# A change to a kernel

A Trainium2 kernel in Tile. Each change is traced through the code before it is run; then its result is given, and at the end why.

## The inputs

From the reference program:

~~~python
D_MODEL = 1024
BATCH = 1
SEQ = 1024
DEPTH = 2
N_MIXERS = 4
DN_ALPHA = (2.0 * DEPTH) ** 0.25
DN_BETA = (8.0 * DEPTH) ** -0.25
LN_EPS = 1e-5
GDN_HEADS = 8
GDN_DK = D_MODEL // GDN_HEADS
GDN_DV = D_MODEL // GDN_HEADS
GDN_CONV = 4
GDN_CHUNK = 64
RET_HEADS = 4
RET_DK = D_MODEL // RET_HEADS
RET_DV = 2 * D_MODEL // RET_HEADS
RET_CHUNK = 128
RET_ROPE_BASE = 10000.0
GMLP_CHUNK = 128
GMLP_WIDTH = 2 * D_MODEL
GMLP_GROUPS = 8
SB_HEADS = 16
SB_DH = D_MODEL // SB_HEADS
SB_BLOCK = 128
FFN_HIDDEN = ((8 * D_MODEL // 3 + 255) // 256) * 256
FFN_CONV = 3
kernel_name = 'hybrid_interleaved_gdn_ret_gmlp_sb_trunk'
F32 = jnp.float32
_drawn_inputs = setup_inputs
def setup_inputs(seed: int = 0) -> dict:
    key = jax.random.key(seed)
    ks = jax.random.split(key, 32)
    D, F = D_MODEL, FFN_HIDDEN
    def nrm(i, shape, scale):
        return jax.random.normal(ks[i], shape, F32) * scale
    gdn_qkv = 2 * GDN_HEADS * GDN_DK + GDN_HEADS * GDN_DV
    gdn_in = gdn_qkv + GDN_HEADS * GDN_DV + 2 * GDN_HEADS
    ret_in = 2 * RET_HEADS * RET_DK + 2 * RET_HEADS * RET_DV
    a_vals = jax.random.uniform(ks[14], (GDN_HEADS,), F32, 1.0, 16.0)
    dt = jnp.exp(jax.random.uniform(ks[15], (GDN_HEADS,), F32, math.log(1e-3), math.log(1e-1)))
    return {
        'x': nrm(0, (BATCH, SEQ, D), 1.0),
        'c': nrm(1, (BATCH, D), 1.0),
        'cond_w': nrm(2, (D, D), D ** -0.5),
        'cond_b': nrm(3, (D,), 0.01),
        'ada_w': nrm(4, (DEPTH, D, 6 * D), 0.1 * D ** -0.5),
        'ada_b': nrm(5, (DEPTH, 6 * D), 0.01),
        'ln_g': 1.0 + nrm(6, (DEPTH, 2, D), 0.02),
        'ln_b': nrm(7, (DEPTH, 2, D), 0.02),
        'ffn_up': nrm(8, (DEPTH, D, 2 * F), D ** -0.5),
        'ffn_conv_w': nrm(9, (DEPTH, FFN_CONV, F), FFN_CONV ** -0.5),
        'ffn_conv_b': nrm(10, (DEPTH, F), 0.01),
        'ffn_down': nrm(11, (DEPTH, F, D), DN_BETA * F ** -0.5),
        'gdn_w_in': nrm(12, (D, gdn_in), D ** -0.5),
        'gdn_conv_w': nrm(13, (GDN_CONV, gdn_qkv), GDN_CONV ** -0.5),
        'gdn_a_log': jnp.log(a_vals),
        'gdn_dt_bias': dt + jnp.log(-jnp.expm1(-dt)),
        'gdn_norm_w': 1.0 + nrm(16, (GDN_DV,), 0.02),
        'gdn_w_out': nrm(17, (GDN_HEADS * GDN_DV, D), DN_BETA * (GDN_HEADS * GDN_DV) ** -0.5),
        'ret_w_in': nrm(18, (D, ret_in), D ** -0.5),
        'ret_w_out': nrm(19, (RET_HEADS * RET_DV, D), DN_BETA * (RET_HEADS * RET_DV) ** -0.5),
        'gmlp_w_in': nrm(20, (D, 2 * GMLP_WIDTH), D ** -0.5),
        'gmlp_ln_g': 1.0 + nrm(21, (GMLP_WIDTH,), 0.02),
        'gmlp_ln_b': nrm(22, (GMLP_WIDTH,), 0.02),
        'gmlp_w_s': nrm(23, (GMLP_GROUPS, GMLP_CHUNK, GMLP_CHUNK), GMLP_CHUNK ** -0.5),
        'gmlp_b_s': 1.0 + nrm(24, (GMLP_GROUPS, GMLP_CHUNK), 0.01),
        'gmlp_w_out': nrm(25, (GMLP_WIDTH, D), DN_BETA * GMLP_WIDTH ** -0.5),
        'sb_w_in': nrm(26, (D, 3 * D), D ** -0.5),
        'sb_w_out': nrm(27, (D, D), DN_BETA * D ** -0.5),
    }
def setup_inputs(seed=0):
    import zlib
    import numpy as np
    out = dict(_drawn_inputs(seed))
    spreads = {}
    factors = {'cond_b': 32.393, 'ada_b': 4.77, 'ffn_conv_b': 8.0, 'gdn_norm_w': 22.961}
    for name, (base, spread) in spreads.items():
        noise = np.random.default_rng([zlib.crc32(name.encode()), seed]).standard_normal(out[name].shape)
        drawn = base * np.exp(spread * noise) if base else spread * noise
        out[name] = __import__('jax').numpy.asarray(drawn.astype(out[name].dtype))
    for name, factor in factors.items():
        out[name] = (out[name] * factor).astype(out[name].dtype)
    return out
~~~

## The kernel

This version passes the check below. Parts that the changes do not touch are left out, as marked.

~~~python
import math
from contextlib import ExitStack, nullcontext
import numpy as np
import concourse.bass as bass
from concourse import mybir
from concourse._compat import with_exitstack
F32 = mybir.dt.float32
F32R = mybir.dt.float32r
AF = mybir.ActivationFunctionType
ALU = mybir.AluOpType
AX = mybir.AxisListType
P = 128
D = 1024
S = 1024
KT = D // P
HALF = 512
NCH = S // P
GH = 8
RH = 4
F = 2816
NF = F // P
HP = 3000
ABLK = ("11", "12", "22", "S1", "S2", "S3", "S4")
ALPHA = 4.0 ** 0.25
BAL = {"r11": 0, "r12": 0, "r22": 0, "rS1": 0, "rS2": 0, "rS3": 0, "rS4": 0, "rw21": 0, "rwT1": 0, "rwT2": 0, "rwT3": 0, "rwT4": 0, "rn": 0, "rh": 1, "011": 0, "012": 0, "022": 0, "0S1": 0, "0S2": 0, "0S3": 0, "0S4": 0, "0w21": 0, "0wT1": 0, "0wT2": 0, "0wT3": 0, "0wT4": 0, "0n": 1, "0h": 0, "f11": 0, "f12": 0, "f22": 0, "fS1": 0, "fS2": 0, "fS3": 0, "fS4": 0, "fw21": 0, "fwT1": 0, "fwT2": 0, "fwT3": 0, "fwT4": 0, "fn": 1, "fh": 0, "gw": 99, "gh": 0, "gn": 3, "b1": 0, "b2": 0, "b3": 0, "b4": 0, "bT": 0, "ba": 0, "rw11": 0, "rw22": 0, "0w11": 0, "0w22": 0, "fw11": 0, "fw22": 0}
LN_EPS = 1e-5
@with_exitstack
def trunk_kernel(ctx: ExitStack, tc, A):
    nc = tc.nc
    pe, act, dve, pool, sp = nc.tensor, nc.scalar, nc.vector, nc.gpsimd, nc.sync
    cp = ctx.enter_context(tc.tile_pool(name="cp", bufs=1))
    sb = ctx.enter_context(tc.tile_pool(name="sb", bufs=1))
    ps = ctx.enter_context(tc.tile_pool(name="ps", bufs=4, space=bass.MemoryType.PSUM))
    dr = ctx.enter_context(tc.tile_pool(name="dr", bufs=1, space=bass.MemoryType.DRAM))
    BUFS = {"hTa": 8, "hTb": 8, "qkv": 20, "aux": 4, "auh": 8, "lane": 4, "cv": 4, "ada": 1,
            "wr": 2, "wh": 2, "wl": 2, "t2": 3, "sm": 14, "sm2": 6, "st": 8, "s8": 6, "S": 6, "qx": 3, "fs": 1, "xT": 2}
    def tl(tag, shape, dt=F32, name=None):
        return sb.tile(shape, dt, tag=tag, name=name or tag, bufs=BUFS[tag])
    def two(tag, dt=F32, name=None):
        if tag in ("qkv", "auh"):
            return tl(tag, [P, HALF], dt, name), tl(tag, [P, HALF], dt, name)
        t = tl(tag, [P, 2, HALF], dt, name)
        return t[:, 0], t[:, 1]
    def ct(name, shape, dt=F32):
        return cp.tile(shape, dt, tag=name, name=name)
    def acc_tile():
        return ps.tile([P, HALF], F32, tag="acc", name="acc", bufs=4)
    def mm_tile():
        return ps.tile([P, HALF], F32, tag="mm", name="mm", bufs=2)
    def sc_tile():
        return ps.tile([P, HALF], F32, tag="sc", name="sc", bufs=2)
    def acc4():
        return [acc_tile(), acc_tile(), acc_tile(), acc_tile()]
    def bc(ap, n):
        return ap.unsqueeze(2).to_broadcast([ap.shape[0], ap.shape[1], n])
    def bm(ap, n):
        return ap.unsqueeze(1).to_broadcast([ap.shape[0], n, ap.shape[1]])
    def v4(ap):
        return ap.rearrange("p (c f) -> p c f", f=P)
    def flat(ap):
        return ap.rearrange("p a b -> p (a b)")
    def hs(half):
        return slice(half * HALF, (half + 1) * HALF)
    xs = [dr.tile([S, D], F32, tag=f"xs{i}", name=f"xs{i}") for i in range(3)]
    oTd = [dr.tile([GH, P, S], F32, tag="oTd0", name="oTd0")]
    def split(dst_h, dst_l, src, eng=dve):
        anchor["sp"] = act.activation(dst_h, src, AF.Copy)
        eng.tensor_tensor(dst_l, src, dst_h, ALU.subtract)
    anchor = {}
    def after(key):
        return tc.issue_after(anchor[key].ins) if key in anchor else nullcontext()
    def kn(ap):
        return ap.rearrange("p (k n) -> p k n", n=P)
    def load_w(src, tags=("wh", "wl"), raw="wr", eng=dve):
        wr = tl(raw, [P, D])
        anchor["w"] = sp.dma_start(wr, src)
        wh = tl(tags[0], [P, D], F32R, name="wh")
        wl = tl(tags[1], [P, D], F32R, name="wl")
        split(wh, wl, wr, eng)
        return kn(wh), kn(wl)
    def mm3(acc, w, k, hl, first, last, mm=pe.matmul):
        wh, wl = w
        mm(acc, wl[:, k], hl[0], start=first, stop=False)
        mm(acc, wh[:, k], hl[1], start=False, stop=False)
        mm(acc, wh[:, k], hl[0], start=False, stop=last)
    bg, pend = [], []
    bg_ps = [None]
    bg_tag = ["wr"]
    def bg_step(tile=mm_tile):
        bg_ps[0] = tile
        for p in pend:
            p[0] -= 1
        while pend and (pend[0][0] <= 0 or not bg):
            pend.pop(0)[1]()
            if not bg:
                break
        if bg:
            nxt = bg.pop(0)()
            if nxt:
                pend.append(list(nxt))
    rowq, rowp = [], []
    def row_step():
        if rowp:
            rowp.pop()()
        if rowq:
            nxt = rowq.pop(0)()
            if nxt:
                rowp.append(nxt[1])
    def gemm_feat(src, hT_, step=True):
        w = load_w(src)
        accs = [acc_tile() for _ in hT_]
        for a, ht in zip(accs, hT_):
            for k in range(KT):
                mm3(a, w, k, ht[k], k == 0, k == KT - 1)
        if step:
            bg_step(acc_tile)
        return accs
    cT = ct("cT", [P, KT])
    sp.dma_start(cT, A["cT"])
    dtb = ct("dtb", [P, GH])
    sp.dma_start(dtb, A["gdn_dt_bias"].to_broadcast([P, GH]))
    nea = ct("nea", [P, GH])
    sp.dma_start(nea, A["gdn_a_log"].to_broadcast([P, GH]))
    act.activation(nea, nea, AF.Exp)
    dve.tensor_scalar(nea, nea, -1.0, None, ALU.mult)
    ones = ct("ones", [P, P])
    pool.memset(ones, 1.0)
    mhalf = ct("mhalf", [P, NCH])
    pool.memset(mhalf, -0.5)
    phalf = ct("phalf", [P, NCH])
    pool.memset(phalf, 0.5)
    def col_sum(a, n, tile):
        pt = tile()
        for j in range(n):
            pe.matmul(pt[:, j:j + 1], a[:, j * P:(j + 1) * P], ones[:, 0:1], start=True, stop=True)
        return pt
    def by_cols(banks, w, v, k):
        for j, bank in enumerate(banks):
            pe.matmul(bank[:, 0:1], w[:, j * P:(j + 1) * P], v[:, k:k + 1], start=(k == 0), stop=(k == KT - 1))
    NV = 5
    a0 = tl("wr", [P, NV * P], name="mva")
    cbank = [acc_tile() for _ in range(KT - NV)]
    for k in range(KT):
        w = tl("hTa", [P, D], name="mvw")
        for hf in range(2):
            sp.dma_start(w[:, hs(hf)], A["cond_w"][k * P:(k + 1) * P, hs(hf)])
        wv = w[:, 0:NV * P]
        if k == 0:
            dve.tensor_scalar(a0, wv, cT[:, 0:1], None, ALU.mult)
        else:
            dve.scalar_tensor_tensor(a0, wv, cT[:, k:k + 1], a0, ALU.mult, ALU.add)
        by_cols(cbank, w[:, NV * P:], cT, k)
    vc = ct("vc", [P, VC["n"]])
    sp.dma_start(vc, A["vcols"])
    cst = ct("cst", [P, 3 * P])
    sp.dma_start(cst, A["cst"])
    ident, m_incl, m_low = [cst[:, i * P:(i + 1) * P] for i in range(3)]
    def vcol(name):
        a, n = VC[name]
        return vc[:, a:a + n]
    pt = col_sum(a0, NV, mm_tile)
    e = ct("e", [P, KT])
    for j, bank in enumerate(cbank):
        dve.tensor_add(e[:, NV + j:NV + 1 + j], bank[:, 0:1], vcol("cond_b")[:, NV + j:NV + 1 + j])
    dve.tensor_add(e[:, 0:NV], pt[:, 0:NV], vcol("cond_b")[:, 0:NV])
    act.activation(e, e, AF.Silu)
# ... lines 167 to 169 left out
    def bias_cols(i, j):
        return ada_b[:, i * 48 + j * 8:i * 48 + j * 8 + 8]
    def row_load(src, key=None, eng=sp, tag="auh"):
        t = two(tag, F32, "rowb")
        with after(key):
            for hf in range(2):
                eng.dma_start(t[hf], src[:, hs(hf)].to_broadcast([P, HALF]))
        return t
    def bg_ada(i, j, kind):
        box = {}
        def unit(nh, kp):
            wr = tl(bg_tag[0], [P, 2, HALF], name="mvw")
            c0 = j * D + nh * HALF
            sp.dma_start(wr, A["ada_w"][i, kp * 256:(kp + 1) * 256, c0:c0 + HALF].rearrange("(a p) n -> p a n", p=P))
            return 2 if bg_tag[0] == "xT" else 1, lambda: work(nh, kp, wr)
        def work(nh, kp, wr):
            if kp == 0:
                box["a"] = tl("ada", [P, HALF])
            a = box["a"]
            for kk in range(2):
                k = kp * 2 + kk
                if k == 0:
                    dve.tensor_scalar(a, wr[:, 0], e[:, 0:1], None, ALU.mult)
                else:
                    dve.scalar_tensor_tensor(a, wr[:, kk], e[:, k:k + 1], a, ALU.mult, ALU.add)
            if kp < KT // 2 - 1:
                return
            if kind == "col":
                if nh == 0:
                    vecs[i, j] = ct(f"v{i}{j}", [P, KT])
                gs = slice(4 * nh, 4 * nh + 4)
                v, b = vecs[i, j][:, gs], bias_cols(i, j)[:, gs]
                tp, pt = bg_ps[0](), tl("sm2", [P, 4], name="cs")
                for g in range(4):
                    pe.transpose(tp[:, g * P:(g + 1) * P], a[:, g * P:(g + 1) * P], ident)
                for g in range(4):
                    act.activation(a[:, g * P:(g + 1) * P], tp[:, g * P:(g + 1) * P], AF.Copy, accum_out=pt[:, g:g + 1])
# ... lines 207 to 210 left out
            else:
# ... lines 212 to 214 left out
                pt = bg_ps[0]()
                pe.matmul(pt, ones, a, start=True, stop=True)
                dve.scalar_tensor_tensor(g, pt, 1.0, g, ALU.add, ALU.add)
        for nh in range(2):
            for kp in range(KT // 2):
                bg.append(lambda nh=nh, kp=kp: unit(nh, kp))
    def fold(i, which, ln_idx):
        sh, sc = vecs[i, 3 * which], vecs[i, 1 + 3 * which]
        g = ln_gc[:, ln_idx * 8:ln_idx * 8 + 8]
        b = ln_bc[:, ln_idx * 8:ln_idx * 8 + 8]
        scale = ct(f"fs{i}{which}", [P, KT])
        shift = ct(f"fh{i}{which}", [P, KT])
        dve.tensor_mul(scale, sc, g)
        dve.tensor_mul(shift, sc, b)
        dve.tensor_add(shift, shift, sh)
        return scale, shift
    def build_one(tag, xts, scale, shift, f, eng=dve):
        pt = mm_tile()
        for t in range(4):
            pe.transpose(pt[:, t * P:(t + 1) * P], xts[t][:, f * P:(f + 1) * P], ident)
        tmp = tl("t2", [P, HALF])
        act.activation(tmp, pt, AF.Identity, bias=shift[:, f:f + 1], scale=scale[:, f:f + 1])
        ht = two(tag, F32R, "hT")
        split(ht[0], ht[1], tmp, eng)
        return ht
    def build_hT(tag, xts, scale, shift, fr=range(KT)):
        return [build_one(tag, xts, scale, shift, f) for f in fr]
    def load_row(src, half, t, key=None, tag="lane"):
        xt = tl(tag, [P, D], name="xt")
        r0 = half * HALF + t * P
        with after(key), after("w" if key is None else None):
            sp.dma_start(xt, src[r0:r0 + P, :])
        return xt
    def mma(acc, t, a, w, first, last, mm):
        sl = slice(t * P, (t + 1) * P)
        mm(acc, a[1][:, sl], w[0], start=first, stop=False)
        mm(acc, a[0][:, sl], w[1], start=False, stop=False)
        mm(acc, a[0][:, sl], w[0], start=False, stop=last)
    def normalize(xt, mv, on_act):
        if on_act:
            dve.scalar_tensor_tensor(mv[:, 2:3], mv[:, 0:1], -1.0, mv[:, 3:4], ALU.mult, ALU.mult)
            act.activation(xt, xt, AF.Identity, bias=mv[:, 2:3], scale=mv[:, 3:4])
        else:
            dve.tensor_scalar(xt, xt, mv[:, 0:1], mv[:, 3:4], ALU.subtract, ALU.mult)
    def proj_ln(half, nk, get_hl, wsrc, xsrc, G, key=None, final=None, hooks=(), per=2, tag="lane", done=None, then=()):
# ... lines 260 to 266 left out
        stats = [tl("st", [P, 2, 6]) for _ in range(4)]
        def mmt(acc, t, hl, w, kk, first, last):
            sl = slice(t * P, (t + 1) * P)
            wh, wl = w
            ns = slice(kk * 4, kk * 4 + 4)
            pe.matmul(acc, hl[1][:, sl], wh[:, ns], start=first, stop=False)
            pe.matmul(acc, hl[0][:, sl], wl[:, ns], start=False, stop=False)
            pe.matmul(acc, hl[0][:, sl], wh[:, ns], start=False, stop=last)
# ... lines 275 to 327 left out
    def ln_store(half, t, xts, dst, key):
        r0 = half * HALF + t * P
        anchor[key] = act.dma_start(dst[r0:r0 + P, :], xts[t])
    def gain_rows(n, key, tag="auh"):
        return [row_load(A[nm][n:n + 1, :], key, sp, tag) for nm in ("ln_g", "ln_b")]
    xg = [dr.tile([S, D], F32, tag=f"xg{i}", name=f"xg{i}") for i in range(3)]
    def bg_gain(n, src, dst, tag="lane"):
        gb = []
        def unit(c, r):
            if r == 0:
                gb[:] = [tl("auh", [P, HALF], name="gb") for _ in range(2)]
                with after("wi") if tag == "xT" else nullcontext():
                    for t, nm in zip(gb, ("ln_g", "ln_b")):
                        sp.dma_start(t, A[nm][n:n + 1, hs(c)].to_broadcast([P, HALF]))
            x = tl(tag, [P, HALF], name="xg")
            rs = slice(r * P, r * P + P)
            with after("wi") if tag == "xT" else nullcontext():
                sp.dma_start(x, src[rs, hs(c)])
            if r == 7:
                return gain(x, rs, c)
            return 1, lambda: gain(x, rs, c)
        def gain(x, rs, c):
            pool.tensor_tensor(x, x, gb[0], ALU.mult)
            pool.tensor_tensor(x, x, gb[1], ALU.add)
            (sp if tag == "lane" else pool).dma_start(dst[rs, hs(c)], x)
# ... lines 353 to 355 left out
    def ln_hooks(half, xts, tag, vecs2, out, dst, key, npool=0):
        def build(f):
            out.append(build_one(tag, xts, *vecs2(), f, pool if f < npool else dve))
        return ([lambda f=f: build(f) for f in range(KT)]
                + [lambda t=t: ln_store(half, t, xts, dst, key) for t in range(4)])
    def build_T(B, xts, scale, shift, tags):
# ... lines 362 to 365 left out
        def put(nm, k, src, eng=dve):
            t = two(tags[nm], F32R, nm)
            split(t[0], t[1], src, eng)
            B[nm][k] = t
        def load(f, tag):
            pt = mm_tile()
            for t in range(4):
                pe.transpose(pt[:, t * P:(t + 1) * P], xts[t][:, f * P:(f + 1) * P], ident)
            tmp = tl(tag, [P, HALF], name="bt")
            act.activation(tmp, pt, AF.Identity, bias=shift[:, f:f + 1], scale=scale[:, f:f + 1])
            return tmp
# ... lines 377 to 382 left out
        one = tl("S", [P, P], F32R, name="one")
        act.activation(one, ident, AF.Copy)
        def whole(b, k):
            pt = mm_tile()
            for i, x in enumerate(B[b][k]):
                pe.matmul(pt, one, x, start=(i == 0), stop=(i == 1))
            return pt
        def rest():
            for k in range(4):
                t1, b22 = raw[k]
                x11 = whole("11", k)
                dve.tensor_sub(b22, b22, t1)
                put("T3", k, b22, pool if BAL["b3"] & 1 << k else dve)
                dve.tensor_add(b22, b22, x11)
                put("T2", k, b22, pool if BAL["bT"] & 1 << k else dve)
                dve.tensor_sub(t1, t1, x11)
                put("T1", k, t1, pool if BAL["b1"] & 1 << k else dve)
                dve.tensor_sub(b22, whole("21", k), b22)
                put("T4", k, b22)
# ... lines 402 to 414 left out
        act.activation(oh, acc, AF.Copy, scale=w[:, 3:4])
# ... lines 416 to 421 left out
    def ssq_tile(ti, tr):
        o = feats[ti]
        r = ssq[ti] = ct(f"ssq{ti}", [P, NCH])
        for half in range(2):
# ... lines 426 to 430 left out
            for c in range(4):
                n = half * 4 + c
                cs = slice(c * P, (c + 1) * P)
                act.activation(sq[:, cs], pt[:, cs], AF.Square, accum_out=r[:, n:n + 1])
        if ti < GH:
            dve.tensor_scalar(r, r, 1e-6, 1e-6 * P, ALU.add, ALU.mult)
        else:
            dve.tensor_scalar(r, r, 1e-6, None, ALU.add)
    sc1 = ct("v01", [P, KT])
    sh1 = ct("v00", [P, KT])
    hT = [[], []]
    first = [None, GH, GH + 1, 0]
    ws = []
    accs = [None, None]
    mw = {}
    raw1 = []
    AB = 4 * GH
    def load_first(n):
        ti = first[n]
        raw1.append(tl("hTa", [P, KT * AB if ti is None else D], name="wr"))
        sp.dma_start(raw1[n], A["gdn_wab"] if ti is None else A["gdn_wqkv"][ti])
    def split_first(n):
        if first[n] is None:
            w = tl("wh", [P, KT * AB], F32R, name="wab")
            act.activation(w, raw1[n], AF.Copy)
            wv, rv = [t.rearrange("p (k n) -> p k n", n=AB) for t in (w, raw1[n])]
            dve.tensor_tensor(wv[:, :, AB // 2:], rv[:, :, AB // 2:], wv[:, :, AB // 2:], ALU.subtract)
            ws.append(wv)
            return
        tags = ("wh", "wl") if n == 1 else ("aux", "aux")
        w = [tl(tags[0], [P, D], F32R, name="wh"), tl(tags[1], [P, D], F32R, name="wl")]
        split(w[0], w[1], raw1[n])
        ws.append((kn(w[0]), kn(w[1])))
    def mod_loads(g):
        w = mw[g] = [tl("hTb" if g < 2 else "qkv", [P, HALF] if g > 1 else [P, 2, HALF], name="mvw") for _ in range(4 if g < 2 else 8)]
        for j, t in enumerate(w):
            sp.dma_start(t, A["ada0"][g][:, 2 * j:2 * j + 2] if g < 2 else A["ada0"][g][:, j])
    def mod_mul(g):
        w = mw[g]
        n = 3 * P if g == 0 else HALF
        a = tl("t2", [P, HALF], name="mva")[:, 0:n]
        bank = sc_tile() if g == 0 else None
        for k in range(KT):
            wk = w[k // 2][:, k % 2] if g < 2 else w[k]
            if k == 0:
                dve.tensor_scalar(a, wk[:, 0:n], e[:, 0:1], None, ALU.mult)
            else:
                dve.scalar_tensor_tensor(a, wk[:, 0:n], e[:, k:k + 1], a, ALU.mult, ALU.add)
            if g == 0:
                by_cols([bank], wk[:, n:], e, k)
        return a, bank
    def mod_sum(g, a, bank):
        c0 = 2 * g
        c = slice(c0, c0 + 2)
        if g == 0:
            pt = col_sum(a, 3, sc_tile)
            dve.tensor_add(sh1[:, 1:2], bank[:, 0:1], bias_cols(0, 0)[:, 1:2])
            dve.tensor_add(sh1[:, 0:1], pt[:, 2:3], bias_cols(0, 0)[:, 0:1])
        else:
            pt = col_sum(a, 4, mm_tile)
            dve.tensor_add(sh1[:, c], pt[:, 2:4], bias_cols(0, 0)[:, c])
        dve.scalar_tensor_tensor(sc1[:, c], pt[:, 0:2], 1.0, bias_cols(0, 1)[:, c], ALU.add, ALU.add)
    def mod_cols(g):
        mod_sum(g, *mod_mul(g))
    xT = {}
    def turn(half, f):
        pt = mm_tile()
        for t in range(4):
            pe.transpose(pt[:, t * P:(t + 1) * P], xt[half][t][f // 4][:, f % 4 * P:(f % 4 + 1) * P], ident)
        return pt
    def hold(half, fs):
        for f in fs:
            if half == 0 and f > 3:
                if f % 2 == 0:
                    xT["w"] = tl("wr", [P, 2, HALF], name="xT")
                t = xT["w"][:, f % 2]
            else:
                t = tl("auh" if half else "xT", [P, HALF], name="xT")
            act.activation(t, turn(half, f), AF.Copy)
            xT[half, f] = t
    def first_h(half, f):
        src = xT[half, f] if (half, f) in xT else turn(half, f)
        tmp = tl("t2", [P, HALF])
        act.activation(tmp, src, AF.Identity, bias=sh1[:, f:f + 1], scale=sc1[:, f:f + 1])
        ht = two(("hTa", "hTb")[half], F32R, "hT")
        split(ht[0], ht[1], tmp)
        hT[half].append(ht)
    def first_mm(half, f, n):
        if accs[half] is None:
            accs[half] = [sc_tile(), sc_tile()] if half else acc4()
        acc, ht, last = accs[half][n], hT[half][f], f == KT - 1
        if n:
            mm3(acc, ws[n], f, ht, f == 0, last)
        else:
            pe.matmul(acc[0:AB], ws[0][:, f], ht[0], start=(f == 0), stop=False)
            pe.matmul(acc[0:AB], ws[0][:, f], ht[1], start=False, stop=last)
    def first_k(half, f):
        first_h(half, f)
        for n in range(2 if half else 4):
            first_mm(half, f, n)
    xt = [[tl("lane", [P, 2, HALF], name="xt") for _ in range(4)], [[None, None] for _ in range(4)]]
    xt[0] = [(t[:, 0], t[:, 1]) for t in xt[0]]
    def load_x(half, c):
        for t in range(4):
            if half:
                xt[1][t][c] = tl("auh", [P, HALF], name="xt")
            r0 = half * HALF + t * P
            sp.dma_start(xt[half][t][c], xin[r0:r0 + P, hs(c)])
    mod_loads(0)
    load_x(0, 0)
    for n in range(4):
        load_first(n)
    mod_loads(1)
    load_x(0, 1)
    m0 = mod_mul(0)
    split_first(0)
    hold(0, range(2, 4))
    for f in range(2):
        xT[0, f] = turn(0, f)
    mod_sum(0, *m0)
    for f in range(2):
        first_h(0, f)
        split_first(1 + f)
        for k in range(f + 1):
            first_mm(0, k, 1 + f)
        if f:
            first_mm(0, 1, 1)
        first_mm(0, f, 0)
    split_first(3)
    for f in range(2):
        first_mm(0, f, 3)
    mod_cols(1)
    hold(0, range(4, 8))
    mod_loads(2)
    load_x(1, 0)
    first_k(0, 2)
    first_k(0, 3)
    mod_cols(2)
    hold(1, range(4))
    mod_loads(3)
    load_x(1, 1)
    first_k(0, 4)
    first_k(0, 5)
    mod_cols(3)
    for f in range(4):
        first_k(1, f)
    first_k(0, 6)
    first_k(0, 7)
    for f in range(4, 8):
        first_k(1, f)
    abh = []
    prevs = {}
    def first_out(n, half, acc):
        ti = first[n]
        if ti is None:
            t = tl("cv", [P, 516], name="ab")
            act.activation(t[0:AB, 0:HALF], acc[0:AB], AF.Copy)
            abh.append(t)
            return
        if half == 0:
            feats[ti] = two("qkv", F32, "qkv")
        prevs[ti] = conv_half(ti, acc, half, feats[ti], prevs.get(ti))
    for half in range(2):
        for n, acc in enumerate(accs[half]):
            first_out(n, half, acc)
    m_lowr = ct("m_lowr", [P, P], F32R)
    act.activation(m_lowr, m_low, AF.Copy)
    def c64(name, dt=F32):
        return ct(name, [P, NCH, GH], dt)
    U, DT, R, St = {}, {}, {}, {}
    cj, ir = {}, {}
    RTX = {}
    clk = [0.0]
    pin = [None]
    events = {}
    def pq(inst, cost):
        if pin[0] is not None:
            tc.add_manual_dep(inst.ins, pin[0].name,
                              mybir.DependencyInfo(mybir.DependencyClass.NoSync, mybir.DependencyReason.DATA),
                              reason="issue order")
        pin[0] = inst.ins
        clk[0] += cost
    COST = {32: 0.067, 64: 0.119, 128: 0.224, HALF: 0.229}
    def pm(out, lhsT, rhs, start=True, stop=True, cost=None):
        pq(pe.matmul(out, lhsT, rhs, start=start, stop=stop), cost or COST[out.shape[-1]])
    def ptr(out, src):
        pq(pe.transpose(out, src, ident), 0.109)
    def after_ev(*names):
        return ("ev", names)
    def emit(name, lat=0.0):
        events[name] = clk[0] + lat
    def run(todo):
        pin[0] = None
        live_streams = [[pr, g, 0.0, None] for pr, g in todo]
        while live_streams:
            best = None
            nxt = None
            for s in live_streams:
                if s[3] is not None:
                    if callable(s[3]):
                        if s[3]():
                            s[3], s[2] = None, clk[0]
                    elif all(n in events for n in s[3]):
                        s[2], s[3] = max(events[n] for n in s[3]), None
                if s[3] is not None:
                    continue
                if s[2] <= clk[0] + 1e-9:
                    if best is None or s[0] < best[0]:
                        best = s
                elif nxt is None or s[2] < nxt:
                    nxt = s[2]
            if best is None:
                assert nxt is not None, [(s[1].__name__, s[1].gi_frame.f_lineno, s[3], free) for s in live_streams]
                clk[0] = nxt
                continue
            r = next(best[1], "end")
            if r == "end":
                live_streams.remove(best)
            elif isinstance(r, list):
                live_streams += [[pr, g, clk[0], None] for pr, g in r]
            elif isinstance(r, tuple):
                best[3] = r[1]
            elif callable(r):
                best[3] = r
            else:
                best[2] = clk[0] + r
    def fx(ti, n):
        return feats[ti][n // 4][:, n % 4 * P:(n % 4 + 1) * P]
    def q4s(q4):
        return slice(q4 * 4, (q4 + 1) * 4)
    free = {"qkv": 20 - 2 * (len(first) - 1), "lane": 4, "aux": 0, "auh": 8, "t2": 3, "xT": 2}
    def take(tag, n):
        while free[tag] < n:
            yield lambda: free[tag] >= n
        free[tag] -= n
    def give(tag, n):
        free[tag] += n
# ... lines 668 to 671 left out
    def gates():
        for q4 in range(2):
            pt = mm_tile()
            for c in range(4):
                pq(pe.transpose(pt[:, c * P:c * P + AB], abh[q4][0:AB, c * P:(c + 1) * P], ident[0:AB, 0:AB]), 0.109)
            pv = v4(pt)
            cs = slice(q4 * 4, (q4 + 1) * 4)
# ... lines 679 to 696 left out
        pt = mm_tile()
        for j, m in enumerate((m_incl, m_low, ones)):
            pm(pt[:, j * 64:(j + 1) * 64], m, flat(g64))
        act.activation(eg.rearrange("p a c h -> p (a c h)"), pt[:, 0:192], AF.Exp)
        dve.tensor_scalar(negc, egc, -1.0, None, ALU.mult)
    Ld = dr.tile([GH, P, S], F32, tag="Ld", name="Ld")
    mneg = ct("mneg", [P, P])
    dve.tensor_scalar(mneg, m_incl, 1e30, -1e30, ALU.mult, ALU.add)
    def decay(h):
        home = "auh" if h > 3 else "t2"
        for q4 in range(2):
# ... lines 708 to 712 left out
            pt = acc_tile() if h > 3 else sc_tile()
            pm(pt, m_lowr, gm[1], start=True, stop=False)
            pm(pt, m_lowr, gm[0], start=False, stop=True)
            dve.tensor_tensor(U[h][:, q4s(q4)], v4(pt), bm(mneg, 4), ALU.add)
            give(home, 2)
    def t_decay(p):
        yield after_ev(("g",), ("DD", p - 1), ("T", p // 2 - 1))
        for h in pairs[p]:
            yield from take("aux", 1)
            U[h] = tl("aux", [P, NCH, P], name="U")
            yield from decay(h)
        yield LAT["mm"]
        for h in pairs[p]:
            act.activation(flat(U[h]), flat(U[h]), AF.Exp)
            sp.dma_start(Ld[h], flat(U[h]))
        emit(("DD", p), LAT["exp"])
    def t_path(g):
        heads = quads[g]
        X = None
        if g:
            yield after_ev(*[("Sh", h) for h in quads[g - 1]])
        for hh, h in enumerate(heads):
# ... lines 735 to 759 left out
            if X is None:
                yield from take("lane", 1)
                X = tl("lane", [P, 32, 32], name="X")
# ... lines 763 to 768 left out
        Y = tl("lane", [P, 32, 32], name="Y")
        dve.transpose(flat(Y), flat(X))
        T = tl("lane", [P, 32, 32], name="T")
# ... lines 772 to 782 left out
        RX = tl("lane", [P, 32, 32], name="RX")
        dve.transpose(flat(RX), flat(T))
        TP = tl("lane", [P, 32, 32], name="TP")
        act.activation(TP, T.rearrange("p i j -> p j i"), AF.Copy)
        TX = tl("lane", [P, 32, 32], name="TX")
# ... lines 788 to 791 left out
    def rx(h, n):
        return R[h][n // 4][:, n % 4 * P:n % 4 * P + P]
    def dx_(h, n):
        return DT[h, n // 4][:, n % 4 * P:n % 4 * P + P]
    def t_chain(p):
# ... lines 797 to 804 left out
        RX, TX = RTX[p // 2]
        cx = p % 2 * 16
        yield from take("lane", 1)
        def block(out, src):
            if p % 2:
                dve.tensor_copy(out, src)
            else:
                act.activation(out, src, AF.Copy)
# ... lines 813 to 916 left out
        tiles = two(home, F32, "DT")
# ... lines 918 to 930 left out
    def vrx(h, n):
        return fx(2 * GH + h, n)
# ... lines 933 to 996 left out
        pt = acc_tile()
        for c in range(4):
            ptr(pt[:, c * P:(c + 1) * P], o[:, c])
        act.activation(d, v4(pt), AF.Copy, scale=norm_w)
# ... lines 1001 to 1009 left out
    zd = dr.tile([GH, P, S], F32, tag="zd", name="zd")
    def ssq_late(ti):
        yield LAT["ssq"]
        ssq_tile(ti, ptr)
        if ti in away:
            give("xT", 1)
            emit(("st", ti))
        else:
            emit(("f", ti), 1.0)
    qd = dr.tile([3 * GH, P, S], F32, tag="qd", name="qd")
    away = []
    def load_q(p):
        for h in pairs[p]:
            yield after_ev(("st", h), ("T0", p), ("T0", p - 1))
            yield from take("lane", 1)
            feats[h] = two("lane", F32, "q")
            for half in range(2):
                sp.dma_start(feats[h][half], qd[h, :, hs(half)])
            emit(("f", h), LAT["ld"])
    def filler(items):
        wnext = []
        def fetch(i):
            parked = set()
            for j, (kind, ti) in enumerate(items):
                if kind == "s":
                    parked.add(ti)
                elif kind == "h" or (kind == "c" and ti in parked):
                    continue
                if j >= i:
                    wnext.append(load_w(A["gdn_wz" if kind == "z" else "gdn_wqkv"][ti]))
                    return
        for i, (kind, ti) in enumerate(items):
# ... lines 1042 to 1096 left out
    LAT = {"kk": 4.4, "v": 6.0, "exp": 3.2, "ld": 6.0, "g1": 12.0, "gm": 3.2, "mm": 2.2, "T": 6.0, "X": 11.0, "fs": 5.3, "T0": 10, "t1": 3.4, "t2": 3.3, "t3": 3.0, "D": 2.7, "s1": 1.4, "s2": 1.3, "s3": 1.6, "tail": 14.0, "ssq": 9.3, "fv": 4.0}
# ... lines 1098 to 1100 left out
    K, V = GH, 2 * GH
# ... lines 1102 to 1128 left out
    def out_hl(raws):
        done = {}
        def get(half, k):
            hl = done.pop((half, k), None)
            if hl is None:
                hl = two("hTb", F32R, "hl")
                split(hl[0], hl[1], raws[k][half])
                if len(raws) == GH:
                    done[half, k] = hl
            return hl
        return get
    def c_of(q, a, b):
        if b is None:
            return a
        dve.tensor_tensor(b, a, b, ALU.add)
        return b
    wpre, wnext_up, far = {}, [], [False]
    def preload():
        while wnext_up:
            u = wnext_up.pop(0)
            wpre[u.offset] = load_w(u, *([("hTb", "hTb")] if far[0] else []))
    def strassen(hT0, xts, scale, shift, items, tags=("hTb", "hTb", "qkv", "qkv", "aux"), direct=False, late=()):
        B = {"11": hT0[:4], "21": hT0[4:]}
        nblk = [0]
        nacc = [0]
        def mm_on(*a, **kw):
            return pe.matmul(*a, skip_group_check=True, **kw)
        held = {}
        def side(n, s):
            out = []
            for u in items[n][:2]:
                w = held.pop(u.offset, None) or wpre.pop(u.offset, None) or load_w(u, *([(tags[0], tags[0])] if n and not s and far[0] else []))
                if n == 0 and s == 0:
                    held[u.offset] = w
                X = acc_tile()
                for i, b in enumerate((("11", "21"), ("12", "22"))[s]):
                    for k in range(4):
                        mm3(X, w, k + 4 * i, B[b][k], i == 0 and k == 0, i == 1 and k == 3)
                out.append(X)
            return out
        ahead, sinks = {}, {}
        for n in (1, 0):
            X = side(n, 0)
# ... lines 1172 to 1184 left out
        def block(src):
            n = nblk[0]
            nblk[0] += 1
            t = tl(("wh", "wl")[n % 2], [P, 2, HALF], F32R, name="wb")
            split(t[:, 0], t[:, 1], src)
            return kn(t[:, 0]), kn(t[:, 1])
        def prod(src, b, onto=None, w=None):
            w = w or block(src)
            if onto is None:
                nacc[0] += 1
                acc = (acc_tile, acc_tile, sc_tile)[nacc[0] % 3]()
            else:
                acc = onto
            for k in range(4):
                mm3(acc, w, k, B[b][k], onto is None and k == 0, k == 3, mm_on if onto is not None else pe.matmul)
            return acc
        def psub(x, y, op=ALU.subtract):
            t = mm_tile()
            dve.tensor_tensor(t, x, y, op)
            return t
        def drain(n):
            for _ in range(min(n, len(late))):
                late.pop(0)()
        def wino(n, sink):
# ... lines 1209 to 1214 left out
            def copy_of(X, tag="cv"):
                t = tl(tag, [P, 516] if tag == "cv" else [P, HALF], name="pc")[:, 0:HALF]
                act.activation(t, X, AF.Copy)
                return t
            X = prod(a11, "11")
# ... lines 1220 to 1223 left out
            Z = prod(s1, "T1")
# ... lines 1225 to 1247 left out
        for n in range(2):
# ... lines 1249 to 1253 left out
            X = side(n, 1)
# ... lines 1255 to 1273 left out
    def ablk_of(src, tag="cv"):
        def ablk(nm, j):
            raw = tl(tag, [P, 516 if tag == "cv" else HALF], name="ar")[:, 0:HALF]
            anchor["w"] = anchor["a"] = sp.dma_start(raw, src[j, ABLK.index(nm)])
            return raw
        return ablk
    def proj_gen(nj, ablk, wsrc, slots, xsrc, G, final, ln_next, tag, ltags, dst, key, mm=pe.matmul, gate=None):
# ... lines 1281 to 1286 left out
        C, X, R = {}, {}, {}
        def keep(which, j):
            t = slots[which]
            if t == "qkv":
                return tl(t, [P, HALF], name="Bw")
            if j % 2 == 0:
                box[which] = tl(t, [P, 2, HALF], name="Bw")
            return box[which][:, j % 2]
        src = {"11": "11", "21": "21", "T1": "12", "T2": "22", "T3": "11", "T4": "21"}
        def load_b(bn, j):
            if bn not in src:
                return
            if bn == "11":
                t = C[j] = keep("c", j)
            elif bn == "T2":
                t = X[j] = keep("x", j)
            else:
                t = R[bn, j] = tl("qkv", [P, HALF], name="Br")
            m = src[bn]
            anchor["w"] = sp.dma_start(t, wsrc[(m[1] == "2") * 1, j][:, hs((m[0] == "2") * 1)])
# ... lines 1307 to 1349 left out
        def xh(half, t, nh):
            x = xts[half][t]
            return x[nh] if isinstance(x, tuple) else x[:, hs(nh)]
        def finish(half, t, nh, c):
            dve.tensor_tensor(c, c, G[nh], ALU.mult)
            xv = xh(half, t, nh)
            dve.scalar_tensor_tensor(xv, xv, ALPHA, c, ALU.mult, ALU.add)
            dve.bn_stats(stats[half][t][:, nh], xv)
# ... lines 1358 to 1378 left out
        def f1(t, acc):
            act.activation(p1[t], acc, AF.Copy)
        def f2(t, acc):
            if gate:
                c = tl("qkv", [P, HALF], name="c")
                dve.tensor_add(c, acc, p1[t])
                c11.append(c)
                return
            dve.tensor_add(p1[t], acc, p1[t])
            later.append(lambda: finish(0, t, 0, p1[t]))
            later.append(lambda: norm(0, t))
        def f5(t, acc):
            act.activation(p5[t], acc, AF.Copy)
        def f6(t, acc):
            u2.append(tl("cv", [P, 516], name="u2")[:, 0:HALF])
            if gate:
                dve.tensor_add(u2[t], acc, p1[t])
            else:
                act.activation(u2[t], acc, AF.Copy)
        def f3(t, acc):
            dve.tensor_add(u2[t], acc, u2[t])
            later.append(lambda: finish(0, t, 1, u2[t]))
            if gate:
                later.append(lambda: norm(0, t))
        def f7(t, acc):
            act.activation(u2[t], acc, AF.Copy)
            later.append(lambda: dve.tensor_add(p5[t], u2[t], p5[t]))
            if gate:
                later.append(lambda: dve.tensor_add(p5[t], p5[t], p1[t]))
            later.append(lambda: finish(1, t, 1, p5[t]))
        def f4(t, acc):
            if gate:
                dve.tensor_add(acc, acc, p1[t])
            finish(1, t, 0, acc)
            norm(1, t)
# ... lines 1414 to 1420 left out
        def mm_on(*args, **kw):
            return pe.matmul(*args, skip_group_check=True, **kw)
        def pm_on(*args, **kw):
            pq(mm_on(*args, **kw), 0.216)
# ... lines 1425 to 1500 left out
    def proj_st(g):
        while True:
            try:
                next(g)
            except StopIteration as e:
                return e.value
    def layer_tail(i, mix, wout, xsrc, x_mid, x_out, ln_next, final):
# ... lines 1508 to 1533 left out
        ad = dr.tile([NF // 2, 7, P, HALF], F32, tag=f"ad{i}", name=f"ad{i}")
# ... lines 1535 to 1538 left out
            def gate_start():
                g.extend(tl("lane", [P, D], name="g") for _ in range(2))
                def gate(q, a, b):
                    dst = g[q // 2][:, hs(q % 2)]
                    if b is None:
                        act.activation(dst, a, AF.Copy)
                    else:
                        dve.tensor_tensor(dst, a, b, ALU.add)
                return gate
# ... lines 1548 to 1561 left out
            def conv():
                for q in (1, 3, 0, 2) if fp == 0 else range(4):
                    if fp < 2:
                        late.append(lambda q=q: conv_q(q))
                    else:
                        conv_q(q)
            def store(nm, q):
                sp.dma_start(ad[fp, ABLK.index(nm)], o[q])
# ... lines 1570 to 1584 left out
                            def one(d=d, x=x, y=y, op=op, nm=nm):
                                (dve if fp == 0 else pool).tensor_tensor(o[d], o[x], o[y], op)
                                store(nm, d)
# ... lines 1588 to 1596 left out
        slots = {"c": "hTa", "x": "qkv"}
# ... lines 1598 to 1604 left out
        pt = mm_tile()
# ... lines 1606 to 1613 left out
    def next0():
        if not fbox:
            while bg or pend:
                bg_step()
            fbox["f"] = fold(1, 0, 1)
        return fbox["f"]
# ... lines 1620 to 1627 left out
    def trig(h, j):
        key = j or ("q", h)
        if key not in cs:
            cs[key] = [two("auh", F32, "trig") for _ in range(2)]
            for i, t in enumerate(cs[key]):
                for hf in range(2):
                    sp.dma_start(t[hf], (A["trig"][i] if j else A["trigq"][h, i])[:, hs(hf)])
        return cs[key]
    qd = dr.tile([2, RH, 2, P, S], F32, tag="qd", name="qd")
    gd = dr.tile([16, P, S], F32, tag="gd", name="gd")
    od = dr.tile([8, 7, P, HALF], F32, tag="od", name="od")
# ... lines 1639 to 1660 left out
    def gate_item(u):
        def start():
            def sink(q, a, b):
                c = c_of(q, a, b) if b is not None else tl("cv", [P, 516], name="sg")[:, 0:HALF]
                act.activation(c, a if b is None else c, AF.Silu)
                act.dma_start(gd[u + q // 2][:, hs(q % 2)], c)
            return sink
        return A["ret_wg"][u], A["ret_wg"][u + 1], start, None
# ... lines 1669 to 1672 left out
    B = strassen(h0, xts, sc_r, sh_r, [gate_item(0), gate_item(2)] + mixed, ("hTa", "aux", "qkv", "qkv", "hTa"), True)
# ... lines 1674 to 1727 left out
    def core(h):
# ... lines 1729 to 1770 left out
        emit(("core", h))
    def ret_back(h, n, po):
        st = tl("st", [P, 2, 6], name="rst")
        dve.bn_stats(st[:, 0], po)
# ... lines 1775 to 1780 left out
        on = tl("t2", [P, HALF], name="on")
        dve.tensor_scalar(on, po, mv[:, 0:1], mv[:, 3:4], ALU.subtract, ALU.mult)
        s4 = slice(n % 4 * P, (n % 4 + 1) * P)
        def pair_view(t):
            return t.rearrange("p (j a f) -> p a j f", a=2, f=P)
        def blk(nm):
            return od[2 * h:2 * h + 2, ABLK.index(nm), :, s4].rearrange("j p t -> p j t")
# ... lines 1788 to 1795 left out
        pt = mm_tile()
# ... lines 1797 to 1812 left out
    def load_qk(h, j):
        out = []
        for hf in range(2):
            t = two(("aux", "auh")[j], F32, "qk")
            for d in range(2):
                sp.dma_start(t[d], qd[j, h, d][:, hs(hf)])
            out.append(t)
        return out
    RL = {"v": 2.57, "q": 5.9, "f": 3.35, "p": 0.55, "c": 2.75, "b": 3.21, "o": 4.42}
    va = [[] for _ in range(RH)]
    def ret_fill():
        for h in range(RH):
            for half in range(2):
                yield from ret_v(h, half)
        while bg or pend:
            bg_step()
        for r in mix[0]:
            if r == "P2":
                return
            yield r
    def start_out():
        slots = {"c": "hTb", "x": "hTb"}
        mix.append(proj_gen(8, ablk_of(od, "qkv"), A["ret_wout"], slots, xg[0], rows[1, 2], None,
                            lambda: mix[1], "hTa", ("qkv", "hTb", 4, 4, "r"), xs[2], ("mid", 1), pm, lambda j: after_ev(("ob", j // 2))))
        assert next(mix[0]) == "ops"
# ... lines 1838 to 1863 left out
_PARTS = [("cond_b", 8), ("ada_b", 96), ("ln_g", 32), ("ln_b", 32), ("gdn_conv", 96), ("norm_w", 1),
          ("ffn_conv0", 3 * NF), ("ffn_conv1", 3 * NF), ("ffn_convb0", NF), ("ffn_convb1", NF), ("zeta", RH)]
VC = {}
# ... lines 1867 to 1871 left out
def _units(w):
    k, n = w.shape
    return w.reshape(k // P, P, n // P, P).transpose(2, 1, 0, 3).reshape(n // P, P, (k // P) * P)
def _kunits(w):
    k, n = w.shape
    return w.reshape(k // 256, 2, P, n // HALF, HALF).transpose(3, 0, 2, 1, 4).reshape(n // HALF, k // 256, P, 1024)
def _cols(v):
    return v.reshape(-1, P).T
def _constants():
# ... lines 1881 to 1895 left out
    c["trigq"] = (tr[None] * np.tile(xi, (1, S // P))[:, None, None, :]).astype(f)
# ... lines 1897 to 1935 left out
def kernel(**inputs):
# ... lines 1937 to 1941 left out
    for name, a in _layout({k: np.asarray(v) for k, v in inputs.items()}).items():
        a = np.ascontiguousarray(a)
        arrays[f"in_{name}"] = a
        A[name] = nc.dram_tensor(f"in_{name}", a.shape, mybir.dt.from_np(a.dtype), kind="ExternalInput").ap()
    A["out"] = nc.dram_tensor("out_0_dram", (S, D), F32, kind="ExternalOutput").ap()
# ... lines 1947 to 1951 left out
~~~

## The check

Each version is built for the chip and then run in the instruction-level simulator with its race detector on. The run must end, and the outputs must be finite and agree with the reference within bounds. A version can fail by a data race, a semaphore race, a deadlock, NaN or inf, wrong values, a read of memory that it has not written, or a refusal by the build. The simulator fills memory that was never written with NaN and refuses most reads of bytes that still belong to an earlier tile. Tile gives a tile its slot at its first write; tiles of one tag take their slots in the order in which the code first writes them, while other ready work may be reordered; a deadlock over slots is found when the kernel is built.

## Change 1, to the kernel above

~~~diff
--- before.py
+++ after.py
@@ -129,14 +129,25 @@
     pool.memset(mhalf, -0.5)
     phalf = ct("phalf", [P, NCH])
     pool.memset(phalf, 0.5)
+    clk = [0.0]
+    pin = [None]
+    def pq(inst, cost):
+        if pin[0] is not None:
+            tc.add_manual_dep(inst.ins, pin[0].name,
+                              mybir.DependencyInfo(mybir.DependencyClass.NoSync, mybir.DependencyReason.DATA),
+                              reason="issue order")
+        pin[0] = inst.ins
+        clk[0] += cost
+    def po(out, lhsT, rhs, start, stop):
+        pq(pe.matmul(out, lhsT, rhs, start=start, stop=stop), 0.0)
     def col_sum(a, n, tile):
         pt = tile()
         for j in range(n):
-            pe.matmul(pt[:, j:j + 1], a[:, j * P:(j + 1) * P], ones[:, 0:1], start=True, stop=True)
+            po(pt[:, j:j + 1], a[:, j * P:(j + 1) * P], ones[:, 0:1], True, True)
         return pt
     def by_cols(banks, w, v, k):
         for j, bank in enumerate(banks):
-            pe.matmul(bank[:, 0:1], w[:, j * P:(j + 1) * P], v[:, k:k + 1], start=(k == 0), stop=(k == KT - 1))
+            po(bank[:, 0:1], w[:, j * P:(j + 1) * P], v[:, k:k + 1], k == 0, k == KT - 1)
     NV = 5
     a0 = tl("wr", [P, NV * P], name="mva")
     cbank = [acc_tile() for _ in range(KT - NV)]
@@ -440,14 +451,14 @@
     sh1 = ct("v00", [P, KT])
     hT = [[], []]
     first = [None, GH, GH + 1, 0]
-    ws = []
+    ws = {}
     accs = [None, None]
     mw = {}
-    raw1 = []
+    raw1 = {}
     AB = 4 * GH
     def load_first(n):
         ti = first[n]
-        raw1.append(tl("hTa", [P, KT * AB if ti is None else D], name="wr"))
+        raw1[n] = tl("hTa", [P, KT * AB if ti is None else D], name="wr")
         sp.dma_start(raw1[n], A["gdn_wab"] if ti is None else A["gdn_wqkv"][ti])
     def split_first(n):
         if first[n] is None:
@@ -455,12 +466,12 @@
             act.activation(w, raw1[n], AF.Copy)
             wv, rv = [t.rearrange("p (k n) -> p k n", n=AB) for t in (w, raw1[n])]
             dve.tensor_tensor(wv[:, :, AB // 2:], rv[:, :, AB // 2:], wv[:, :, AB // 2:], ALU.subtract)
-            ws.append(wv)
+            ws[n] = wv
             return
         tags = ("wh", "wl") if n == 1 else ("aux", "aux")
         w = [tl(tags[0], [P, D], F32R, name="wh"), tl(tags[1], [P, D], F32R, name="wl")]
         split(w[0], w[1], raw1[n])
-        ws.append((kn(w[0]), kn(w[1])))
+        ws[n] = (kn(w[0]), kn(w[1]))
     def mod_loads(g):
         w = mw[g] = [tl("hTb" if g < 2 else "qkv", [P, HALF] if g > 1 else [P, 2, HALF], name="mvw") for _ in range(4 if g < 2 else 8)]
         for j, t in enumerate(w):
@@ -496,7 +507,7 @@
     def turn(half, f):
         pt = mm_tile()
         for t in range(4):
-            pe.transpose(pt[:, t * P:(t + 1) * P], xt[half][t][f // 4][:, f % 4 * P:(f % 4 + 1) * P], ident)
+            pq(pe.transpose(pt[:, t * P:(t + 1) * P], xt[half][t][f // 4][:, f % 4 * P:(f % 4 + 1) * P], ident), 0.0)
         return pt
     def hold(half, fs):
         for f in fs:
@@ -520,10 +531,10 @@
             accs[half] = [sc_tile(), sc_tile()] if half else acc4()
         acc, ht, last = accs[half][n], hT[half][f], f == KT - 1
         if n:
-            mm3(acc, ws[n], f, ht, f == 0, last)
+            mm3(acc, ws[n], f, ht, f == 0, last, po)
         else:
-            pe.matmul(acc[0:AB], ws[0][:, f], ht[0], start=(f == 0), stop=False)
-            pe.matmul(acc[0:AB], ws[0][:, f], ht[1], start=False, stop=last)
+            po(acc[0:AB], ws[0][:, f], ht[0], f == 0, False)
+            po(acc[0:AB], ws[0][:, f], ht[1], False, last)
     def first_k(half, f):
         first_h(half, f)
         for n in range(2 if half else 4):
@@ -537,47 +548,57 @@
             r0 = half * HALF + t * P
             sp.dma_start(xt[half][t][c], xin[r0:r0 + P, hs(c)])
     mod_loads(0)
+    load_first(1)
     load_x(0, 0)
-    for n in range(4):
-        load_first(n)
+    load_first(0)
+    load_first(2)
+    load_first(3)
     mod_loads(1)
+    load_x(1, 0)
+    mod_loads(2)
     load_x(0, 1)
+    mod_loads(3)
     m0 = mod_mul(0)
     split_first(0)
-    hold(0, range(2, 4))
+    split_first(1)
     for f in range(2):
         xT[0, f] = turn(0, f)
     mod_sum(0, *m0)
     for f in range(2):
         first_h(0, f)
-        split_first(1 + f)
-        for k in range(f + 1):
-            first_mm(0, k, 1 + f)
-        if f:
-            first_mm(0, 1, 1)
-        first_mm(0, f, 0)
-    split_first(3)
-    for f in range(2):
-        first_mm(0, f, 3)
-    mod_cols(1)
-    hold(0, range(4, 8))
-    mod_loads(2)
-    load_x(1, 0)
+        for n in range(2):
+            first_mm(0, f, n)
+    anchor["h"] = anchor["sp"]
+    for n in (2, 3):
+        with after("h"):
+            split_first(n)
+        for f in range(2):
+            first_mm(0, f, n)
+    hold(0, range(2, 4))
+    m1 = mod_mul(1)
+    hold(1, range(2))
+    mod_sum(1, *m1)
+    first_k(1, 0)
+    first_k(1, 1)
     first_k(0, 2)
     first_k(0, 3)
-    mod_cols(2)
-    hold(1, range(4))
-    mod_loads(3)
+    hold(1, range(2, 4))
     load_x(1, 1)
+    m2 = mod_mul(2)
+    first_k(1, 2)
+    hold(0, range(4, 8))
+    mod_sum(2, *m2)
+    first_k(1, 3)
     first_k(0, 4)
     first_k(0, 5)
-    mod_cols(3)
-    for f in range(4):
-        first_k(1, f)
-    first_k(0, 6)
-    first_k(0, 7)
-    for f in range(4, 8):
-        first_k(1, f)
+    m3 = mod_mul(3)
+    first_k(1, 4)
+    mod_sum(3, *m3)
+    first_k(1, 5)
+    for half in range(2):
+        for f in (6, 7):
+            first_k(half, f)
+    pin[0] = None
     abh = []
     prevs = {}
     def first_out(n, half, acc):
@@ -600,16 +621,7 @@
     U, DT, R, St = {}, {}, {}, {}
     cj, ir = {}, {}
     RTX = {}
-    clk = [0.0]
-    pin = [None]
     events = {}
-    def pq(inst, cost):
-        if pin[0] is not None:
-            tc.add_manual_dep(inst.ins, pin[0].name,
-                              mybir.DependencyInfo(mybir.DependencyClass.NoSync, mybir.DependencyReason.DATA),
-                              reason="issue order")
-        pin[0] = inst.ins
-        clk[0] += cost
     COST = {32: 0.067, 64: 0.119, 128: 0.224, HALF: 0.229}
     def pm(out, lhsT, rhs, start=True, stop=True, cost=None):
         pq(pe.matmul(out, lhsT, rhs, start=start, stop=stop), cost or COST[out.shape[-1]])
~~~

### Trace

1. The hunks in order.
 - `clk`, `pin` and `pq` move up. A new `po` wraps `pe.matmul` in `pq`, and `col_sum` and `by_cols` use it (PSUM tags `acc`, `sc`, `mm`).
 - `ws` and `raw1` become dicts keyed by n.
 - `turn` pins its transposes (`mm`).
 - `first_mm` goes through `po`.
 - The schedule is rewritten: load order (tags `hTb`, `hTa`, `lane`, `auh`, `qkv`), order of `split_first`, `hold`, `mod_mul`, `mod_sum`, `first_k`, a new anchor `"h"`, and `pin[0] = None` at the end.
 - The old definitions of `clk`, `pin` and `pq` are removed lower down.

2. Names and signatures. `mm3` calls `mm(acc, wl[:, k], hl[0], start=first, stop=False)`; `po(out, lhsT, rhs, start, stop)` accepts those keywords. `col_sum` passes `True, True` positionally, and `by_cols` passes `k == 0, k == KT - 1`. `pq` needs `tc`, `mybir`, `pin` and `clk`, all defined before the first `by_cols`. `po` is also a parameter of `ret_back`, which only shadows it locally. Each added cost is 0.0, so `clk[0]` is still 0.0 where the later streams start. `run` sets `pin[0] = None` anyway.

3. Dict keys. `load_first` is called for 1, 0, 2, 3, and `split_first` for 0, 1, then 2, 3. Each `raw1[n]` exists before its split. `ws[0]` and `ws[1]` exist before the `for n in range(2)` matmuls, and `ws[2]`, `ws[3]` are each written just ahead of their own. A list would have broken on `load_first(1)` first; the dict closes that.

4. Does the pinned PE order create a cycle? Each edge goes from a PE instruction to the one before it in code order. A cycle would need some tile's first write to wait on a release whose reader comes later in code. So the question becomes whether live tiles fit the slots of each tag in code order; steps 5 to 8 count this.

5. PSUM. `cbank` holds 3 of 4 `acc` until the three `dve.tensor_add`s into `e`; `col_sum(a0, NV, mm_tile)` holds one `mm` until the next add.
 - `mod_mul(0)` takes one `sc`. `turn(0, 0)` and `turn(0, 1)` take both `mm`. `mod_sum(0)` takes the second `sc`, not an `mm`, so nothing waits on the held turns. Both `sc` end inside `mod_sum(0)`.
 - `first_h(0, 0)` and `first_h(0, 1)` read the turns and free both `mm` before `hold(0, range(2, 4))` asks for one.
 - `accs[0]` takes 4 `acc`. `accs[1]` takes 2 `sc` at `first_k(1, 0)`. After that only `mm` is requested (`turn`, and `mod_sum` with g > 0), each drained at once. The banks total 4 + 2 + 2 = 8.

6. `hTa` and `hTb`.
 - `hTa`: 8 `mvw` tiles are released by the cond_w loop, then 4 raws, then h(0,0) and h(0,1), making 6 live. Raws 0 and 1 are already split by then, and raws 2 and 3 are split before h(0,2). At the end 8 hT tiles are live in 8 slots.
 - `hTb`: `mod_loads(0)` and `mod_loads(1)` fill 8. `mod_mul(0)` frees 4, and `m1 = mod_mul(1)` frees the other 4 before h(1,0) is written. Then h(1,0) to h(1,7) fill 8. It closes exactly.

7. `auh`, the tag with the tightest new order. `load_x(1, 0)` writes 4, `hold(1, range(2))` 2, and `hold(1, range(2, 4))` 2, so 8 writes in 8 slots. `load_x(1, 1)` needs 4 more. The readers of `xt[1][t][0]` are turns (1,0) to (1,3), all earlier in code, so 4 slots are free, plus the two of `xT[1, 0]` and `xT[1, 1]` consumed by `first_k(1, 0)` and `first_k(1, 1)`. Had `load_x(1, 1)` preceded `hold(1, range(2, 4))`, the source would still have been live beside new tiles; the printed order avoids that.

8. The other tags.
 - `qkv`: mod loads 2 and 3 give 16 of 20. The 6 tiles of `first_out` come after `mod_mul(2)` and `mod_mul(3)`.
 - `t2` has 3 slots: `a` of m0 ends in `mod_sum(0)` before any `tmp`. With m2, `a` and one `tmp` of `first_k(1, 2)` are live; with m3, `a` and the `tmp` of `first_k(1, 4)`.
 - `xT`: 2 tiles, f = 2 and 3. `wr`: `a0` is finished, so `hold(0, range(4, 8))` takes 2.
 - `wh`: wab and n = 1. `wl`: one. `aux`: four from n = 2, 3.
 - `lane`: the four `xt[0]` tiles.
 Tile shapes per tag do not change, so no SBUF growth arises.

9. Data before use. `load_x(0, 1)` writes `xt[0][t][1]`, first read at `hold(0, range(4, 8))`, later in code. `turn(1, 4)` reads `xt[1][t][1]` after `load_x(1, 1)`.
 Modulation columns: `mod_sum(g)` writes columns 2g and 2g+1.
 - h(0,0), h(0,1), h(1,0), h(1,1) follow g = 0.
 - h(0,2), h(0,3), h(1,2), h(1,3) follow g = 1.
 - h(0,4), h(0,5) and `first_k(1, 4)`, `first_k(1, 5)` follow `mod_sum(2, *m2)`. `first_k(1, 4)` sits before `mod_sum(3)` but needs only column 4.
 - f = 6, 7 follow `mod_sum(3, *m3)`.
 No column is read unwritten.

10. Accumulation order. `hT[half].append(ht)` requires f ascending per half. Half 0 runs 0, 1, 2, 3, 4, 5, 6, 7, and half 1 runs 0, 1, 2, 3, 4, 5, then 6, 7 from the last loop. For n = 2, 3 of half 0 the sequence is f = 0, 1 in the separate loop, then 2 to 7 by `first_k`. So `start` falls at f = 0 and `stop` at f = 7 in each bank, with no term missed or doubled. The Trainium skill (PSUM) says `first_mm` clears the bits of its whole bank; each group keeps its own bank. `col_sum` shares one bank between columns, but each column is a single matmul, so cleared bits cost nothing.

11. The anchor. `anchor["h"] = anchor["sp"]` names the ACT instruction of the split in `first_h(0, 1)`. `after("h")` adds edges from it to the later ACT copies of n = 2, 3. Does that ACT split depend on those copies? It needs `turn(0, 1)`, `sh1` and `sc1`, all earlier in code, so there is no cycle.

12. Do NoSync edges drop a needed wait? `pq` adds only same-engine issue order. Cross-engine reads, such as ACT reading the `turn` bank, are separate pairs tracked from tile accesses. The PE-to-PE pairs are in-order PSUM writes; the Trainium skill (TensorE) says MATMULs start and complete in program order.

13. Unseen parts: `conv_half` and the lines after `act.activation(e, e, AF.Silu)` are left out. The printed change alters neither their inputs nor the final `anchor["sp"]`, which is still the split of h(1,7).

14. Weighing. The riskiest new access is `load_x(1, 1)` into `auh` under pinned PE order, and `hold(1, range(2, 4))`, which precedes it in code, closes it. Next is h(1,0) in `hTb`, closed by `m1 = mod_mul(1)` before it. No fault was met, so the forecast is that the version passes.

Verdict before the run: it passes the check (chance of passing: 91 in 100).

### Result

The version passed the check.

## Why change 1 passed

A near version deadlocked:

~~~text
DeadlockException: Deadlock detected!
Tile xT_358 (needed by I-364, InstActivation from kernel.py::509) is waiting for a slot of tag 'auh' of pool 'sb' (bufs=8); all of that tag's slots are held by xt_197, xt_199, xt_201, xt_203, xt_241, xt_243, xt_245, xt_247.
Tile mm_394 (needed by I-395, InstMatmult from kernel.py::135) is waiting for a slot of tag 'mm' (without tag= or offset=, a tile's tag is its name) of pool 'ps' (bufs=2); all of that tag's slots are held by mm_359, mm_366.
If the tiles on a line above must be live at the same time, raise bufs= for their tag or give some of them another tag.
  line 1955, in kernel: with _tile.TileContext(nc, schedule_with_timeline_sim=True) as tc:
~~~

From that version to this one (the hunks that bear on the fault; 5 others are left out):

~~~diff
--- before.py
+++ after.py
@@ -548,5 +559,4 @@
     load_x(0, 1)
     mod_loads(3)
-    load_x(1, 1)
     m0 = mod_mul(0)
     split_first(0)
@@ -566,25 +578,26 @@
     m1 = mod_mul(1)
     hold(1, range(2))
+    mod_sum(1, *m1)
     first_k(1, 0)
     first_k(1, 1)
-    mod_sum(1, *m1)
     first_k(0, 2)
     first_k(0, 3)
     hold(1, range(2, 4))
+    load_x(1, 1)
     m2 = mod_mul(2)
     first_k(1, 2)
-    first_k(1, 3)
     hold(0, range(4, 8))
     mod_sum(2, *m2)
+    first_k(1, 3)
     first_k(0, 4)
     first_k(0, 5)
     m3 = mod_mul(3)
     first_k(1, 4)
+    mod_sum(3, *m3)
     first_k(1, 5)
-    mod_sum(3, *m3)
-    for f in (6, 7):
-        first_k(0, f)
-    for f in (6, 7):
-        first_k(1, f)
+    for half in range(2):
+        for f in (6, 7):
+            first_k(half, f)
+    pin[0] = None
     abh = []
     prevs = {}
~~~

The tightest place is tag `auh`, with 8 slots. `load_x(1, 0)` writes four tiles there, and `hold(1, range(2))` and `hold(1, range(2, 4))` copy turned columns into four more, filling all 8. Each `xt[1][t][0]` is read by turns (1,0) to (1,3), so none is released before the second `hold`. This version keeps `load_x(1, 1)` after that `hold`. Six tiles then have no later reader: the four sources, and `xT[1, 0]` and `xT[1, 1]`, which `first_k(1, 0)` and `first_k(1, 1)` consumed. Four are needed.

The near version had `load_x(1, 1)` right after `mod_loads(3)`. Eight `xt` tiles then took every `auh` slot, which the message lists as the holders. `xT_358`, likely the first copy of `hold(1, range(2))`, could get none, and the sources could not be released before their later turns. `mm_359` and `mm_366` are likely two turned banks waiting for their copies. `mm_394`, whose line is likely the matmul in `col_sum`, waited behind them.

The deciding rule, that a tile takes its slot at first write and same-tag tiles go in code order, comes from the stated check; the message confirms the full tag. The near version also lacked the PE pins. Moving the load alone is not run.

On a chip. No chip run of this version is shown, and a pass in the simulator leaves that open.

The trace in hindsight. Step 7 decided it: it counts 8 `auh` writes before `load_x(1, 1)`, finds the released sources, and names the earlier placement of that load as the danger, which is the near version's fault.

Step 6 has one miscount, "making 6 live": by its own next sentence raws 0 and 1 are already split, so raws 2 and 3 plus h(0,0) and h(0,1) make 4. Its conclusion stands.

The pass settles that the pinned PE order in step 4 and the `after("h")` edges in step 11 build without a cycle. Step 13 rests on left-out lines, among them `conv_half`.

To carry over. When loads are moved earlier in a Tile kernel, count per tag, in code order, the tiles written before the last reader of the oldest ones. A source and its copies that share one tag must leave a slot for each copy still live until the source's last read, where that read waits behind the copies, as the later turns here do for an `mm` bank.
